# A change to a kernel

A Trainium2 kernel in Tile for eight cores. Each change is traced through the code before it is run; then its result is given, and at the end why.

## The inputs

From the reference program:

~~~python
D_MODEL = 1024
BATCH = 1
SEQ = 512
DEPTH = 2
GRID_W = 64
CTX_LEN = 256
N_MIXERS = 3
N_MOD = 9
D_FF = 2816
MACARON_W = 0.5
NORM_EPS = 1e-6
NEG_INF = -1e9
DA_HEADS = 8
DA_HEAD_DIM = 64
DA_Q_BLOCK = 128
ROPE_BASE = 10000.0
ROPE_PAIRS = DA_HEAD_DIM // 4
NA_HEADS = 16
NA_HEAD_DIM = D_MODEL // NA_HEADS
NA_ROWS = 8
NA_COLS = 16
RW_HEAD = 64
RW_HEADS = D_MODEL // RW_HEAD
RW_DECAY_LORA = 64
RW_AAA_LORA = 64
RW_GATE_LORA = 160
RW_LN_EPS = 64e-5
kernel_name = 'hybrid_diffattn_natten_rwkv7_dit'
_drawn_inputs = setup_float32
def setup_float32(seed: int = 0) -> dict:
    key = jax.random.key(0)
    ks = iter(jax.random.split(key, 48))
    f32 = jnp.float32
    D, F = D_MODEL, D_FF
    n_a, n_b, n_c = [len(range(m, DEPTH, N_MIXERS)) for m in range(N_MIXERS)]
    def nrm(shape, scale):
        return jax.random.normal(next(ks), shape, f32) * scale
    def gain(shape):
        return 1.0 + nrm(shape, 0.05)
    return {
        'x': nrm((BATCH, SEQ, D), 1.0),
        'c': nrm((BATCH, D), 1.0),
        'ctx': nrm((BATCH, CTX_LEN, D), 1.0),
        'c_ctx': nrm((D,), 1.0),
        'ada_w': nrm((DEPTH, D, N_MOD * D), 0.5 * D ** -0.5),
        'ada_b': nrm((DEPTH, N_MOD * D), 0.02),
        'norm_g': gain((DEPTH, 6, D)),
        'ffn_w_in': nrm((DEPTH, 2, D, 2 * F), D ** -0.5),
        'ffn_w_out': nrm((DEPTH, 2, F, D), F ** -0.5),
        'da_w_in': nrm((n_a, D, 3 * D), D ** -0.5),
        'da_w_out': nrm((n_a, D, D), D ** -0.5),
        'da_lambda': nrm((n_a, 4, DA_HEAD_DIM), 0.1),
        'da_subln_g': gain((n_a, 2 * DA_HEAD_DIM)),
        'na_w_in': nrm((n_b, D, 3 * D), D ** -0.5),
        'na_w_out': nrm((n_b, D, D), D ** -0.5),
        'na_rpb': nrm((n_b, NA_HEADS, 2 * NA_ROWS - 1, 2 * NA_COLS - 1), 0.2),
        'rw_mu': jax.random.uniform(next(ks), (n_c, 6, D), f32),
        'rw_w_in': nrm((n_c, D, 3 * D), D ** -0.5),
        'rw_w_out': nrm((n_c, D, D), D ** -0.5),
        'rw_w0': jax.random.uniform(next(ks), (n_c, 2, D), f32, -6.0, -1.0),
        'rw_w1': nrm((n_c, 2, D, RW_DECAY_LORA), D ** -0.5),
        'rw_w2': nrm((n_c, 2, RW_DECAY_LORA, D), 0.1 * RW_DECAY_LORA ** -0.5),
        'rw_a0': nrm((n_c, 2, D), 0.1),
        'rw_a1': nrm((n_c, 2, D, RW_AAA_LORA), D ** -0.5),
        'rw_a2': nrm((n_c, 2, RW_AAA_LORA, D), RW_AAA_LORA ** -0.5),
        'rw_g1': nrm((n_c, D, RW_GATE_LORA), D ** -0.5),
        'rw_g2': nrm((n_c, RW_GATE_LORA, D), RW_GATE_LORA ** -0.5),
        'rw_k_k': 0.85 + nrm((n_c, D), 0.05),
        'rw_k_a': gain((n_c, D)),
        'rw_r_k': nrm((n_c, RW_HEADS, RW_HEAD), 0.1),
        'rw_ln_g': gain((n_c, D)),
        'rw_ln_b': nrm((n_c, D), 0.02),
    }
def setup_float32(seed=0):
    import zlib
    import numpy as np
    out = dict(_drawn_inputs(seed))
    spreads = {}
    factors = {'da_subln_g': 3.453, 'na_rpb': 5.283}
    for name, (base, spread) in spreads.items():
        noise = np.random.default_rng([zlib.crc32(name.encode()), seed]).standard_normal(out[name].shape)
        drawn = base * np.exp(spread * noise) if base else spread * noise
        out[name] = __import__('jax').numpy.asarray(drawn.astype(out[name].dtype))
    for name, factor in factors.items():
        out[name] = (out[name] * factor).astype(out[name].dtype)
    return out
def setup_inputs():
    return {k: jnp.asarray(v).astype(jnp.bfloat16) for k, v in setup_float32(0).items()}
~~~

## The kernel

This version passes the check below.

~~~python
import math
import numpy as np
import ml_dtypes
import concourse.bass as bass
from concourse import mybir
FP = mybir.dt.float32
BF = mybir.dt.bfloat16
ACT = mybir.ActivationFunctionType
ALU = mybir.AluOpType
AX = mybir.AxisListType
GROUPS = [list(range(8))]
EPS = 1e-6
FSH = 352
FCH = [(0, 128), (128, 128), (256, 96)]
LAM_INIT = 0.8 - 0.6 * math.exp(0.0)
WIN0 = [0, 8, 24, 32]
def input_shard_spec():
    ax = ("core_a", "core_b", "hbm")
    return {"x": (None, ax, None), "ctx": (None, ax, None)}
def _bf(a):
    return np.ascontiguousarray(a.astype(np.float32)).astype(ml_dtypes.bfloat16)
def _rope_tables():
    t = np.arange(512)
    pos = np.stack([t // 64, t % 64], axis=0).astype(np.float32)
    freq = (10000.0 ** (-np.arange(16, dtype=np.float32) / 16)).astype(np.float32)
    cos = np.zeros((128, 512), np.float32)
    sin = np.zeros((128, 512), np.float32)
    for p in range(128):
        axis, pair = (p % 64) // 32, p % 16
        ang = pos[axis] * freq[pair]
        cos[p], sin[p] = np.cos(ang), np.sin(ang)
    return cos, sin
def _perm():
    m = np.zeros((128, 128), np.float32)
    for d in range(128):
        if (d % 32) < 16:
            m[d + 16, d] = -1.0
        else:
            m[d - 16, d] = 1.0
    return m
def _window_onehot():
    w = np.zeros((32, 64, 32), np.float32)
    for c in range(64):
        start = min(max(c - 8, 0), 48)
        for k in range(32):
            kc = WIN0[c // 16] + k
            if start <= kc < start + 16:
                w[kc - c + 15, c, k] = 1.0
            else:
                w[31, c, k] = -1e9
    return w.reshape(32, 2048)
class Kern:
    def __init__(self, tc, ins, outs):
        self.tc, self.nc, self.ins, self.out = tc, tc.nc, ins, outs[0]
    def exchange(self, out, in_, stream, **pat):
        with self.tc.collective(replica_groups=GROUPS, shared_outs=[out], sems=1, stream=stream) as cc:
            inc = cc.remote_dma_broadcast_einops(out, in_, remote_sem=cc.sems[0], **pat)
            cc.wait_inc(cc.sems[0], inc, acquire=[out])
    def plan_loads(self):
        self.todo, self.have, self.gate, self.slots, self.tag_of, self.stop = [], {}, None, {}, {}, ("wo", 0)
        self.plan_ada("p", 0, 0, 384)
        self.plan_win(0, 0)
        self.plan_wout(0, 0)
        self.plan_ada("q", 0, 3072, 768)
        self.plan_qkv("da", 0)
        self.plan_wo("da", 0)
        self.plan_win(0, 1)
        self.plan_wout(0, 1)
        self.plan_ada("r", 1, 0, 1152)
        self.plan_win(1, 0)
        self.plan_wout(1, 0)
        self.plan_qkv("na", 1)
        self.plan_wo("na", 1)
        self.plan_win(1, 1)
        self.plan_wout(1, 1)
    def plan(self, key, shape, tag, bufs, pieces):
        self.slots.setdefault(tag, bufs)
        def first():
            self.slots[tag] -= 1
            self.tag_of[key] = tag
            self.have[key] = self.wp.tile(shape, BF, name=tag, tag=tag, bufs=bufs)
        for i, f in enumerate(pieces):
            self.todo.append((key, tag, first if i == 0 else None, f))
    def after_gate(self, d):
        if self.gate is not None:
            self.tc.add_manual_dep(d.ins, self.gate.ins.name, mybir.DependencyInfo(mybir.DependencyClass.Sync, mybir.DependencyReason.DATA), reason="paced load")
    def pop(self, i=0):
        key, tag, first, f = self.todo.pop(i)
        if first:
            first()
        o, src = f(self.have[key])
        self.after_gate(self.nc.sync.dma_start(out=o, in_=src))
    def tick(self, inst, n=1):
        self.gate = inst
        for _ in range(n):
            seen = set()
            for i, (key, tag, first, f) in enumerate(self.todo):
                if key == self.stop:
                    return
                if key not in seen and (first is None or (self.slots[tag] > 0 and tag not in seen)):
                    self.pop(i)
                    break
                seen |= {key, tag}
            else:
                return
    def done(self, *keys):
        for k in keys:
            self.slots[self.tag_of[k]] += 1
    def need(self, *keys):
        while True:
            i = next((i for i, t in enumerate(self.todo) if t[0] in keys), None)
            if i is None:
                break
            self.pop(i)
        r = [self.have[k] for k in keys]
        return r if len(r) > 1 else r[0]
    def plan_win(self, l, i):
        src = self.ins["ffn_w_in"][l, i].rearrange("(k p) f -> p k f", p=128)
        pc = []
        for k in range(0, 8, 4):
            for s in range(2):
                pc.append(lambda t, s=s, k=k: (t[:, k : k + 4, s, :], src[:, k : k + 4, bass.ds(self.pid * FSH + s * 2816, FSH)]))
        self.plan(("win", l, i), [128, 8, 2, FSH], "win", 2, pc)
    def plan_wout(self, l, i):
        src = self.ins["ffn_w_out"][l, i].rearrange("(r j) d -> j r d", j=FSH)
        for c, (o, n) in enumerate(FCH):
            self.plan(("wout", l, i, c), [128, 8, 1024], "wout", 5, [
                lambda t, h=h, o=o, n=n: (t[0:n, 2 * h : 2 * h + 2, :], src[o : o + n, 2 * h : 2 * h + 2, :]) for h in range(4)])
    def plan_qkv(self, name, l):
        src = self.ins[name + "_w_in"][0].rearrange("(k p) f -> p k f", p=128)
        self.plan(("wqkv", l), [128, 8, 3, 128], "wqkv", 1, [
            lambda t, s=s: (t[:, :, s, :], src[:, :, bass.ds(self.pid * 128 + s * 1024, 128)]) for s in range(3)])
    def plan_wo(self, name, l):
        srco = self.ins[name + "_w_out"][0].rearrange("(r p) d -> p r d", p=128)
        self.plan(("wo", l), [128, 8, 1024], "wout", 5, [
            lambda t, h=h: (t[:, 2 * h : 2 * h + 2, :], srco[:, 2 * h : 2 * h + 2, :]) for h in range(4)])
    def plan_ada(self, tag, l, off, per):
        src = self.ins["ada_w"][l].rearrange("(k p) f -> p k f", p=128)
        for j in range(0, per, 384):
            self.plan(("ada", tag, j // 384), [128, 8, 384], "ada", 3, [
                lambda t, j=j, k=k: (t[:, k : k + 4, :], src[:, k : k + 4, bass.ds(self.pid * per + off + j, 384)]) for k in (0, 4)])
    def ada_mm(self, nw, tag, bias, M, between=None):
        nc = self.nc
        ws = [self.need(("ada", tag, j)) for j in range(nw)]
        n = 3 * nw
        ps = self.ps.tile([128, 16, 2], FP, name="adaps", tag="st")
        for i in range(n):
            for k in range(8):
                o = 128 * (i % 3)
                nc.tensor.matmul(ps[:, i, :], ws[i // 3][:, k, o : o + 128], self.cT[:, k, :], start=(k == 0), stop=(k == 7))
        mine = self.cp.tile([128, n, 2], FP, name="adam" + tag)
        with self.tc.high_priority():
            nc.vector.tensor_copy(mine[:], ps[:, 0:n, :])
        self.done(*[("ada", tag, j) for j in range(nw)])
        every = self.cp.tile([128, 8, n, 2], FP, name="adae" + tag)
        self.exchange(every[:], mine[:], "m", repeat="R p n t -> S p R n t")
        if between:
            between()
        nc.vector.tensor_tensor(
            out=M, in0=every[:].rearrange("p r n t -> p (r n) t"),
            in1=bias.unsqueeze(2).to_broadcast([128, 8 * n, 2]), op=ALU.add)
    def derive(self, l, s, coef):
        nc, M, g = self.nc, self.M[l], self.gT
        A = self.cp.tile([128, 8, 2], FP, name=f"A{l}{s}")
        G = self.cp.tile([128, 8, 2], FP, name=f"G{l}{s}")
        m = lambda j: M[:, 8 * j : 8 * j + 8, :]
        gb = lambda j: g[:, 6 * l + j, :].unsqueeze(2).to_broadcast([128, 8, 2])
        nc.vector.scalar_tensor_tensor(out=A[:], in0=m(3 * s + 1), scalar=1.0, in1=gb(2 * s), op0=ALU.add, op1=ALU.mult)
        nc.vector.scalar_tensor_tensor(out=G[:], in0=m(3 * s + 2), scalar=coef, in1=gb(2 * s + 1), op0=ALU.mult, op1=ALU.mult)
        return A, m(3 * s), G
    def rsqrt(self, out, ms, scale, tag):
        n = ms.shape[-1]
        l = self.sp.tile([128, n], FP, name="lnm", tag="lnm" + tag)
        self.nc.scalar.activation(out=l[:], in_=ms, func=ACT.Ln, scale=scale, bias=self.eps[:])
        return self.nc.scalar.activation(out=out, in_=l[:], func=ACT.Exp, scale=-0.5)
    def rstd(self, sq, n, tag):
        nc = self.nc
        ss = self.ps.tile([128, 512], FP, name="ss", tag="st")
        for k in range(8):
            nc.tensor.matmul(ss[:, 0:n], self.ones1024[:], sq[:, k, :], start=(k == 0), stop=(k == 7))
        r = self.sp.tile([128, n], BF, name="rstd", tag="rstd" + tag)
        self.rsqrt(r[:], ss[:, 0:n], 1.0, tag)
        return r[:].unsqueeze(1).to_broadcast([128, 4, n])
    def bc(self, v, t, n):
        return v[:, :, t : t + 1].to_broadcast([128, v.shape[1], n])
    def square(self, st, src):
        sq = self.sp.tile([128, 8, st["n"]], BF, name="sq", tag="sq" + st["name"], bufs=1)
        self.nc.scalar.activation(out=sq[:, 0:4, :], in_=src[:, 0:4, :], func=ACT.Square)
        self.nc.scalar.activation(out=sq[:, 4:8, :], in_=src[:, 4:8, :], func=ACT.Square)
        return sq
    def start(self, st, s, late=False):
        if st["s"] == s:
            return
        st["s"] = s
        nc, h, n, t, nm = self.nc, st["h"], st["n"], st["t"], st["name"]
        nx = 2 if nm == "x" else 1
        with self.tc.high_priority():
            sq = self.square(st, h)
            ha = h
            if not late:
                ha = self.sp.tile([128, 8, n], BF, name="ha", tag="ha" + nm)
                nc.vector.tensor_tensor(out=ha[:], in0=h[:], in1=self.bc(self.mods[s][0], t, n), op=ALU.mult)
            rb = self.rstd(sq, n, nm)
            u = self.sp.tile([128, 8, n], BF, name="u", tag="u" + nm, bufs=1)
            st["ug"] = []
            step = 8 // nx
            for i in range(nx):
                for k in range(i * step, i * step + step, 4):
                    q = slice(k, k + 4)
                    ui = nc.vector.tensor_tensor(out=u[:, q, :], in0=ha[:, q, :], in1=rb, op=ALU.mult)
                    if not late:
                        ui = nc.vector.tensor_tensor(out=u[:, q, :], in0=u[:, q, :], in1=st["B"][s][:, q, :], op=ALU.add)
                ug = self.xp.tile([128, 8, step, n], BF, name="ug", tag=f"ug{nm}{i}")
                self.exchange(ug[:], u[:, i * step : i * step + step, :], nm + str(i), repeat="R p k f -> S p R k f")
                st["ug"].append(ug)
        st["u_i"] = ui
    def modulate(self, st, s):
        A, B, _ = self.mods[s]
        t = st["t"]
        for k in range(8):
            v = self.ug(st, k)
            self.nc.vector.tensor_scalar(out=v, in0=v, scalar1=A[:, k, t : t + 1], scalar2=B[:, k, t : t + 1], op0=ALU.mult, op1=ALU.add)
    def ug(self, st, k):
        step = 8 // len(st["ug"])
        return st["ug"][k // step][:, :, k % step, :]
    def post(self, st, y, G, out=None):
        nc, h, n, t = self.nc, st["h"], st["n"], st["t"]
        nm = st["name"]
        with self.tc.high_priority():
            sq = self.square(st, y)
            yg = self.sp.tile([128, 8, n], BF, name="yg", tag="ha" + nm)
            nc.vector.tensor_tensor(out=yg[:], in0=y, in1=self.bc(G, t, n), op=ALU.mult)
            rb = self.rstd(sq, n, nm)
            o = h if out is None else out
            for k in (0, 4):
                q = slice(k, k + 4)
                nc.vector.tensor_tensor(out=yg[:, q, :], in0=yg[:, q, :], in1=rb, op=ALU.mult)
                nc.vector.tensor_tensor(out=o[:, q, :], in0=h[:, q, :], in1=yg[:, q, :], op=ALU.add)
    def prep(self, s, sts):
        self.mods[s] = self.derive(s[0], s[1], 1.0 if s[1] == 1 else 0.5)
        for st in sts:
            n, t, nm = st["n"], st["t"], st["name"]
            bx = self.sp.tile([128, 8, n], BF, name="Bx", tag="Bx" + nm)
            self.nc.gpsimd.tensor_copy(bx[:], self.bc(self.mods[s][1], t, n))
            st["B"][s] = bx
    def mm1(self, st, w, lo=0, hi=3, hooks={}, ticks=1):
        nc, n, nm = self.nc, st["n"], st["name"]
        N = 8 * n
        hm = self.hm[nm]
        if lo == 0:
            st["hg"] = [None, None]
        for c in range(lo, hi):
            o, m = FCH[c]
            for s in range(2):
                ps = self.half()
                for k in range(8):
                    mm = nc.tensor.matmul(ps[0:m, 0:N], w[:, k, s, o : o + m], self.ug(st, k), start=(k == 0), stop=(k == 7))
                if s == 0:
                    e = self.sp.tile([128, N], FP, name="sg", tag="sg" + nm)
                    a = ps[0:m, 0:N]
                    nc.scalar.activation(out=e[0:m, :], in_=a, func=ACT.Exp, scale=-1.0)
                    nc.scalar.activation(out=e[0:m, :], in_=e[0:m, :], func=ACT.Ln, bias=1.0)
                    nc.scalar.activation(out=e[0:m, :], in_=e[0:m, :], func=ACT.Exp, scale=-1.0)
                    nc.vector.tensor_tensor(out=e[0:m, :], in0=a, in1=e[0:m, :], op=ALU.mult)
                if s or nm == "x":
                    self.tick(mm, ticks)
                if 2 * c + s in hooks:
                    hooks[2 * c + s]()
            nc.vector.tensor_tensor(
                out=hm[c // 2][0:m, :, c % 2, :], in0=ps[0:m, 0:N].rearrange("p (r f) -> p r f", r=8),
                in1=e[0:m, :].rearrange("p (r f) -> p r f", r=8), op=ALU.mult)
            if c:
                g = self.xp.tile([128, 8, 3 - c, n], BF, name="hg", tag=f"hg{nm}{c}")
                self.exchange(g[:], hm[c // 2][:], nm + str(c - 1), rearrange="R p S c f -> S p R c f")
                st["hg"][c // 2] = g
    def mm2(self, st, wk, lo=0, hi=24, hooks={}, ticks=()):
        nc, n = self.nc, st["n"]
        if lo == 0:
            st["y"] = self.ps.tile([128, 8, 64], FP, name="y", tag="y")
        y = st["y"]
        for j in range(lo, hi):
            c, r = divmod(j, 8)
            m = FCH[c][1]
            w = self.need(wk + (c,))
            for d in range(8):
                mm = nc.tensor.matmul(y[:, d, 0:n], w[0:m, r, 128 * d : 128 * d + 128], st["hg"][c // 2][0:m, r, c % 2, :],
                                      start=(j == 0 and d == 0), stop=(j == 23 and d == 7))
            if j % 8 == 7 and st["last"]:
                self.done(wk + (c,))
            if j in ticks:
                self.tick(mm)
            if j in hooks:
                hooks[j]()
        return y[:, :, 0:n]
    def half(self):
        return self.pb.tile([128, 512], FP, name="half", tag="half", bufs=4, offset=0)
    def big(self, dims=(2, 512)):
        return self.pb.tile([128, *dims], FP, name="big", tag="big", bufs=2, offset=0)
    def new_y(self):
        return self.ps.tile([128, 8, 64], FP, name="y", tag="y")
    def proj_T(self, ps, w, s, st, ticks=0):
        for k in range(8):
            mm = self.nc.tensor.matmul(ps, w[:, k, s, :], self.ug(st, k), start=(k == 0), stop=(k == 7))
        self.tick(mm, ticks)
    def proj_V(self, V, slot, w, st):
        nc, n = self.nc, st["n"]
        g = 128 // n
        nch = 8 // g
        ps = self.ps.tile([128, 4, 128], FP, name="vps", tag="y")
        for i in range(nch):
            for k in range(8):
                for q in range(g):
                    nc.tensor.matmul(ps[n * q : n * q + n, i, :], self.ug(st, k)[:, g * i + q, :], w[:, k, 2, :], start=(k == 0), stop=(k == 7))
        nc.scalar.copy(out=V[:, slot : slot + nch, :], in_=ps[:, 0:nch, :])
    def window_V(self, V, slot, w, st):
        nc = self.nc
        ps = self.ps.tile([128, 512], FP, name="vT", tag="y")
        self.proj_T(ps[:], w, 2, st)
        vw = self.ap.tile([128, 4, 8, 32], BF, name="vw", tag="vw")
        src = ps[:].rearrange("p (r c) -> p r c", r=8)
        def copies():
            for b in range(4):
                eng = nc.vector.tensor_copy if b % 2 else nc.scalar.copy
                eng(out=vw[:, b], in_=src[:, :, WIN0[b] : WIN0[b] + 32])
        def turn():
            pt = self.ps.tile([128, 8, 128], BF, name="vt", tag="st")
            flat = vw[:].rearrange("p b r c -> p (b r c)")
            for j in range(8):
                nc.tensor.transpose(pt[:, j, :], flat[:, 128 * j : 128 * j + 128], self.ident[:])
            nc.vector.tensor_copy(V[:, slot : slot + 8, :], pt[:])
        return copies, turn
    def out_proj(self, st, og, wo, y):
        nc, n = self.nc, st["n"]
        for r in range(8):
            for d in range(8):
                nc.tensor.matmul(y[:, d, 0:n], wo[:, r, 128 * d : 128 * d + 128], og[:, r, :],
                                 start=(r == 0 and d == 0), stop=(r == 7 and d == 7))
        return y[:, :, 0:n]
    def rope(self, ps, scale, dst, between=None):
        nc = self.nc
        raw = self.sp.tile([128, 512], BF, name="raw", tag="raw")
        nc.scalar.activation(out=raw[:], in_=ps, func=ACT.Copy, scale=scale)
        if between:
            between()
        rot = self.half()
        nc.tensor.matmul(rot[:], self.perm[:], raw[:], start=True, stop=True)
        t1 = self.sp.tile([128, 512], BF, name="t1", tag="t1", bufs=1)
        nc.vector.tensor_tensor(out=t1[:], in0=raw[:], in1=self.cos[:], op=ALU.mult)
        t2 = self.sp.tile([128, 512], FP, name="t2", tag="sgx")
        nc.vector.tensor_tensor(out=t2[:], in0=rot[:], in1=self.sin[:], op=ALU.mult)
        nc.vector.tensor_tensor(out=dst, in0=t1[:], in1=t2[:], op=ALU.add)
    def softmax(self, S, nk, j, tag, nm, sm):
        nc = self.nc
        nc.vector.tensor_reduce(out=nm[:, j : j + 1], in_=S, axis=AX.X, op=ALU.max, negate=True)
        p = self.sp.tile([128, 768], BF, name="p", tag=f"p{j}")
        nc.scalar.activation(out=p[:, 0:nk], in_=S, func=ACT.Exp, bias=nm[:, j : j + 1], scale=1.0, accum_out=sm[:, j : j + 1])
        return p
    def diag(self, c, j, scalar2=None):
        d = self.sp.tile([128, 128], BF, name="dg", tag=f"dg{j}")
        self.nc.gpsimd.tensor_scalar(out=d[:], in0=self.ident[:], scalar1=c[:, j : j + 1], scalar2=scalar2, op0=ALU.mult,
                                     **({} if scalar2 is None else {"op1": ALU.mult}))
        return d
    def da_scores(self, qT, qo, kT, nk, ticks):
        nc = self.nc
        ps_ = []
        sm = self.sp.tile([128, 2], FP, name="sm", tag="sm")
        nm = self.sp.tile([128, 2], FP, name="nmax", tag="nmax")
        for j in range(2):
            S = self.big((1024,))
            lo = slice(64 * j, 64 * j + 64)
            for a in range(0, nk, 512):
                b = min(a + 512, nk)
                mm = nc.tensor.matmul(S[:, a:b], qT[lo, qo : qo + 128], kT[lo, a:b], start=True, stop=True)
            ps_.append(self.softmax(S[:, 0:nk], nk, j, "p", nm, sm))
        self.tick(mm, ticks)
        c = self.sp.tile([128, 2], FP, name="cs", tag="cs")
        nc.vector.reciprocal(out=c[:], in_=sm[:])
        return ps_, [self.diag(c, 0), self.diag(c, 1, self.nlam[:])]
    def da_turn(self, pd, nch):
        nc, (p, dg) = self.nc, pd
        pts = self.sp.tile([128, 8, 128], BF, name="pts", tag="pts")
        for a in range(0, nch, 3):
            b = min(a + 3, nch)
            pt = self.ps.tile([128, 4, 128], FP, name="pt", tag="st")
            for c in range(a, b):
                for j in range(2):
                    nc.tensor.matmul(pt[:, c - a, :], p[j][:, 128 * c : 128 * c + 128], dg[j][:], start=(j == 0), stop=(j == 1))
            (nc.vector.tensor_copy if a == 0 else nc.scalar.copy)(out=pts[:, a:b, :], in_=pt[:, 0 : b - a, :])
        return pts
    def da_values(self, pts, V, nch, O, oo):
        nc = self.nc
        for c in range(nch):
            nc.tensor.matmul(O[:, oo : oo + 128], pts[:, c, :], V[:, c, :], start=(c == 0), stop=(c == nch - 1))
    def pipeline(self, scores, n, turn, values, hooks={}, between=()):
        pcs = [scores(0)]
        for f in between[:1]:
            f()
        pcs.append(scores(1))
        for f in between[1:]:
            f()
        for t in range(n):
            pts = turn(pcs[t])
            if t + 2 < n:
                pcs.append(scores(t + 2))
            if t in hooks:
                hooks[t]()
            values(t, pts)
    def da_norm(self, st, Os):
        nc, n, nm = self.nc, st["n"], st["name"]
        nt = 8 * n // 128
        ob = self.sp.tile([128, nt, 128], BF, name="obn", tag="obn" + nm, bufs=1)
        for i, O in enumerate(Os):
            ss = self.sp.tile([128, 2], FP, name="oss", tag="oss")
            for t in range(2):
                sq = self.sp.tile([128, 128], BF, name="osq", tag="osq")
                nc.scalar.activation(out=sq[:], in_=O[:, 128 * t : 128 * t + 128], func=ACT.Square, accum_out=ss[:, t : t + 1])
            r = self.sp.tile([128, 2], FP, name="orstd", tag="orstd")
            self.rsqrt(r[:], ss[:], 1.0 / 128, "o")
            for t in range(2):
                nc.vector.tensor_scalar(out=ob[:, 2 * i + t, :], in0=O[:, 128 * t : 128 * t + 128], scalar1=r[:, t : t + 1], scalar2=None, op0=ALU.mult)
        return ob
    def da_send(self, st, ob):
        nc, n, nm = self.nc, st["n"], st["name"]
        nt = 8 * n // 128
        pt = self.ps.tile([128, 4, 128], BF, name="opt", tag="st")
        for t in range(nt):
            nc.tensor.transpose(pt[:, t, :], ob[:, t, :], self.ident[:])
        om = self.sp.tile([128, 8, n], BF, name="om", tag="om" + nm, bufs=1)
        nc.vector.tensor_scalar(out=om[:].rearrange("p r f -> p (r f)"), in0=pt[:, 0:nt, :].rearrange("p t q -> p (t q)"), scalar1=self.subg[:], scalar2=None, op0=ALU.mult)
        return self.gather_o(st, om)
    def gather_o(self, st, om):
        n, nm = st["n"], st["name"]
        og = self.xp.tile([128, 8, n], BF, name="og", tag="og" + nm)
        self.exchange(og[:], om[:], nm + "0", rearrange="R p S f -> S p R f")
        return og
    def diff_attention(self, sc, sx, s, yx):
        nc = self.nc
        G = self.mods[s][2]
        nxt = (0, 2)
        w = self.need(("wqkv", 0))
        kT = self.ap.tile([128, 768], BF, name="kT", tag="kT")
        qTc = self.ap.tile([128, 256], BF, name="qTc", tag="qTc")
        qTx = self.ap.tile([128, 512], BF, name="qTx", tag="qTx")
        V = self.ap.tile([128, 10, 128], BF, name="V", tag="V")
        pk, pq = self.half(), self.half()
        self.proj_T(pk[:, 0:256], w, 1, sc)
        self.proj_T(pq[:, 0:256], w, 0, sc)
        nc.vector.tensor_copy(kT[:, 0:256], pk[:, 0:256])
        nc.scalar.activation(out=qTc[:], in_=pq[:, 0:256], func=ACT.Copy, scale=0.125)
        self.start(sx, s)
        self.tick(sx["u_i"], 4)
        self.proj_V(V, 0, w, sc)
        Oc = [self.ps.tile([128, 512], FP, name="O", tag="y")]
        self.pipeline(lambda t: self.da_scores(qTc, 128 * t, kT, 256, 2), 2, lambda pd: self.da_turn(pd, 2), lambda t, p: self.da_values(p, V, 2, Oc[0], 128 * t))
        obc = self.da_norm(sc, Oc)
        pk, pq = self.half(), self.half()
        self.proj_T(pk[:], w, 1, sx, 2)
        ogc = self.da_send(sc, obc)
        self.proj_T(pq[:], w, 0, sx, 2)
        self.rope(pk[:], 1.0, kT[:, 256:768])
        self.rope(pq[:], 0.125, qTx[:], lambda: self.proj_V(V, 2, w, sx))
        self.done(("wqkv", 0))
        wo = self.need(("wo", 0))
        self.post(sc, self.out_proj(sc, ogc, wo, self.new_y()), G)
        Ox = []
        def values(t, p):
            if t % 2 == 0:
                Ox.append(self.ps.tile([128, 512], FP, name="O", tag="y"))
            self.da_values(p, V, 6, Ox[-1], 128 * (t % 2))
        self.pipeline(lambda t: self.da_scores(qTx, 128 * t, kT, 768, (4, 4, 2, 0)[t]), 4, lambda pd: self.da_turn(pd, 6), values,
                      {0: lambda: self.start(sc, nxt)})
        w_in = self.need(("win", 0, 1))
        obx = self.da_norm(sx, Ox)
        og = []
        self.mm1(sc, w_in, 0, 2, {2: lambda: og.append(self.da_send(sx, obx))})
        self.mm1(sc, w_in, 2, 3)
        yx = self.out_proj(sx, og[0], wo, self.new_y())
        self.done(("wo", 0))
        wk = ("wout", 0, 1)
        self.mm2(sc, wk, 0, 16, {3: lambda: self.post(sx, yx, G), 15: lambda: self.start(sx, nxt)})
        self.mm2(sc, wk, 16, 24)
    def na_scores(self, b, qT, kT):
        nc = self.nc
        w0 = WIN0[b]
        kx = kT[:, 256:768].rearrange("p (r c) -> p r c", r=8)
        S = self.big()
        for h in range(2):
            nc.tensor.matmul(S[:, h, 256:512], self.ident[:], self.bias[:, b, h, :], start=True, stop=False)
        for h in range(2):
            lo = slice(64 * h, 64 * h + 64)
            q = qT[lo, b, :, :].rearrange("p r c -> p (r c)")
            nc.tensor.matmul(S[:, h, 0:256], q, kT[lo, 0:256], start=False, stop=False)
            mm = nc.tensor.matmul(S[:, h, 256:512], q, kx[lo, :, w0 : w0 + 32], start=False, stop=True)
        self.tick(mm)
        nm = self.sp.tile([128, 2], FP, name="nmax", tag="nmax")
        sm = self.sp.tile([128, 2], FP, name="sm", tag="sm")
        p = [self.softmax(S[:, h, :], 512, h, "p", nm, sm) for h in range(2)]
        c = self.sp.tile([128, 2], FP, name="cs", tag="cs")
        nc.vector.reciprocal(out=c[:], in_=sm[:])
        return p, [self.diag(c, 0), self.diag(c, 1)]
    def na_turn(self, pd):
        nc, (p, dg) = self.nc, pd
        pts = self.sp.tile([128, 8, 128], BF, name="pts", tag="pts")
        for h in range(2):
            pt = self.ps.tile([128, 4, 128], FP, name="pt", tag="st")
            for c in range(4):
                nc.tensor.matmul(pt[:, c, :], p[h][:, 128 * c : 128 * c + 128], dg[h][:], start=True, stop=True)
            (nc.vector.tensor_copy if h == 0 else nc.scalar.copy)(out=pts[:, 4 * h : 4 * h + 4, :], in_=pt[:])
        return pts
    def na_values(self, b, pts, V, O):
        nc = self.nc
        for c in range(4):
            slot = c if c < 2 else 2 * b + c
            for h in range(2):
                lo = slice(64 * h, 64 * h + 64)
                nc.tensor.matmul(O[lo, 128 * b : 128 * b + 128], V[:, slot, 64 * h : 64 * h + 64], pts[:, 4 * h + c, :], start=(c == 0), stop=(c == 3))
    def na_attention(self, sc, sx, s, yx):
        nc = self.nc
        w = self.need(("wqkv", 1))
        kT = self.ap.tile([128, 768], BF, name="kT", tag="kT")
        qT = self.ap.tile([128, 4, 8, 16], BF, name="qT", tag="qTx")
        V = self.ap.tile([128, 10, 128], BF, name="V", tag="V")
        pk = self.half()
        self.proj_T(pk[:, 0:256], w, 1, sc)
        nc.vector.tensor_copy(kT[:, 0:256], pk[:, 0:256])
        self.start(sx, s)
        self.proj_V(V, 0, w, sc)
        pk, pq = self.half(), self.half()
        self.proj_T(pk[:], w, 1, sx)
        self.proj_T(pq[:], w, 0, sx)
        nc.vector.tensor_copy(kT[:, 256:768], pk[:])
        nc.scalar.activation(out=qT[:], in_=pq[:].rearrange("p (r b c) -> p b r c", r=8, b=4), func=ACT.Copy, scale=0.125)
        copies, vturn = self.window_V(V, 2, w, sx)
        O = self.ps.tile([128, 512], FP, name="O", tag="y")
        self.done(("wqkv", 1))
        self.pipeline(lambda b: self.na_scores(b, qT, kT), 4, self.na_turn, lambda b, p: self.na_values(b, p, V, O), between=(copies, vturn))
        wo = self.need(("wo", 1))
        om = self.sp.tile([128, 8, 64], BF, name="om", tag="omx", bufs=1)
        nc.vector.tensor_copy(om[:].rearrange("p r (b c) -> p b r c", b=4), O[:].rearrange("p (b r c) -> p b r c", b=4, r=8))
        og = self.gather_o(sx, om)
        y = self.out_proj(sx, og, wo, self.new_y())
        self.done(("wo", 1))
        self.post(sx, y, self.mods[s][2])
    def na_bias_table(self):
        nc, pid = self.nc, self.pid
        rp = self.cp.tile([32, 32], BF, name="rp")
        nc.vector.memset(rp[:], 1.0)
        self.after_gate(nc.sync.dma_start(out=rp[0:30, 0:31], in_=self.ins["na_rpb"][0].rearrange("h a b -> (h a) b")[bass.ds(pid * 30, 30), :]))
        pt = self.ps.tile([32, 32], BF, name="rpt", tag="st")
        nc.tensor.transpose(pt[:], rp[:], self.ident[0:32, 0:32])
        rpT = self.cp.tile([32, 32], BF, name="rpT")
        nc.vector.tensor_copy(rpT[:], pt[:])
        oh = self.wp.tile([32, 2048], BF, name="oh", tag="ada", bufs=3)
        nc.sync.dma_start(out=oh[:], in_=nc.inline_tensor(_bf(_window_onehot()), name="window_onehot")[:])
        return rpT, oh
    def na_bias(self, rpT, oh):
        nc = self.nc
        tt = self.wp.tile([32, 2048], BF, name="tt", tag="ada", bufs=3)
        for i in range(2):
            ps = self.big((1024,))
            for j in range(2):
                nc.tensor.matmul(ps[0:32, 512 * j : 512 * j + 512], rpT[:], oh[:, 1024 * i + 512 * j : 1024 * i + 512 * j + 512], start=True, stop=True)
            (nc.vector.tensor_copy if i else nc.scalar.copy)(out=tt[:, 1024 * i : 1024 * i + 1024], in_=ps[0:32, :])
        T = self.dp.tile([2, 64, 15, 32], BF, name="T")
        for h in range(2):
            nc.sync.dma_start(out=T[h].rearrange("c a k -> a c k"), in_=tt[15 * h : 15 * h + 15, :].rearrange("a (c k) -> a c k", c=64))
        self.bias = self.cp.tile([128, 4, 2, 256], BF, name="bias")
        for r in range(8):
            for h in range(2):
                nc.sync.dma_start(
                    out=self.bias[16 * r : 16 * r + 16, :, h, :],
                    in_=T[h].rearrange("(b c) a k -> c b (a k)", b=4)[:, :, 32 * (7 - r) : 32 * (15 - r)])
    def da_consts(self):
        nc, ins, cp = self.nc, self.ins, self.cp
        self.perm = cp.tile([128, 128], BF, name="perm")
        self.after_gate(nc.sync.dma_start(out=self.perm[:], in_=nc.inline_tensor(_bf(_perm()), name="rope_perm")[:]))
        cos, sin = _rope_tables()
        self.cos = cp.tile([128, 512], BF, name="cos")
        self.after_gate(nc.sync.dma_start(out=self.cos[:], in_=nc.inline_tensor(_bf(cos), name="rope_cos")[:]))
        self.sin = cp.tile([128, 512], BF, name="sin")
        self.after_gate(nc.sync.dma_start(out=self.sin[:], in_=nc.inline_tensor(_bf(sin), name="rope_sin")[:]))
        lv = cp.tile([128, 4, 64], BF, name="lv")
        self.after_gate(nc.sync.dma_start(out=lv[:], in_=ins["da_lambda"][0].partition_broadcast(128)))
        sg = cp.tile([128, 1], BF, name="sg")
        self.after_gate(nc.sync.dma_start(out=sg[:], in_=ins["da_subln_g"][0].rearrange("(p o) -> p o", o=1)))
        return lv, sg
    def da_lam(self, lv, sg):
        nc, cp = self.nc, self.cp
        self.subg = cp.tile([128, 1], FP, name="subg")
        nc.vector.tensor_scalar(out=self.subg[:], in0=sg[:], scalar1=1.0 - LAM_INIT, scalar2=None, op0=ALU.mult)
        lp = cp.tile([128, 2, 64], FP, name="lp")
        nc.vector.tensor_tensor(out=lp[:], in0=lv[:, 0:4:2, :], in1=lv[:, 1:4:2, :], op=ALU.mult)
        ls = cp.tile([128, 2], FP, name="ls")
        nc.vector.tensor_reduce(out=ls[:], in_=lp[:], axis=AX.X, op=ALU.add)
        le = cp.tile([128, 2], FP, name="le")
        nc.scalar.activation(out=le[:], in_=ls[:], func=ACT.Exp)
        lam = cp.tile([128, 1], FP, name="lam")
        nc.vector.scalar_tensor_tensor(out=lam[:], in0=le[:, 0:1], scalar=LAM_INIT, in1=le[:, 1:2], op0=ALU.add, op1=ALU.subtract)
        self.nlam = cp.tile([128, 1], FP, name="nlam")
        nc.vector.tensor_scalar(out=self.nlam[:], in0=lam[:], scalar1=-1.0, scalar2=None, op0=ALU.mult)
    def run(self):
        tc, nc, ins = self.tc, self.nc, self.ins
        MS = bass.MemoryType
        import contextlib
        with contextlib.ExitStack() as es:
            pool = lambda name, bufs, **k: es.enter_context(tc.tile_pool(name=name, bufs=bufs, **k))
            self.cp = pool("const", 1)
            self.wp = pool("w", 1)
            self.xp = pool("x", 1)
            self.sp = pool("s", 2)
            self.ap = pool("a", 1)
            self.ps = pool("ps", 2, space=MS.PSUM)
            self.pb = pool("pb", 2, space=MS.PSUM)
            self.dp = pool("d", 1, space=MS.DRAM)
            with tc.manual_schedule(engines={mybir.EngineType.PE}):
                self.body()
    def body(self):
        tc, nc, ins, cp = self.tc, self.nc, self.ins, self.cp
        self.pid = pid = nc.partition_id()
        nc.scalar.preload_act_table_set("natural_log_exp_and_others")
        self.ident = cp.tile([128, 128], BF, name="ident")
        nc.sync.dma_start(out=self.ident[:], in_=nc.inline_tensor(_bf(np.eye(128)), name="identity")[:])
        cr = self.wp.tile([32, 1024], BF, name="cr", tag="ada", bufs=3)
        nc.scalar.dma_start(out=cr[:], in_=ins["ctx"][0])
        crow = cp.tile([16, 128], BF, name="crow")
        nc.sync.dma_start(out=crow[0:8, :], in_=ins["c"][0].rearrange("(k p) -> k p", p=128))
        nc.sync.dma_start(out=crow[8:16, :], in_=ins["c_ctx"].rearrange("(k p) -> k p", p=128))
        xr = self.wp.tile([64, 1024], BF, name="xr", tag="ada", bufs=3)
        nc.scalar.dma_start(out=xr[:], in_=ins["x"][0])
        self.plan_loads()
        self.need(("ada", "p", 0))
        self.pop()
        self.pop()
        grow = cp.tile([96, 128], BF, name="grow")
        nc.scalar.dma_start(out=grow[:], in_=ins["norm_g"].rearrange("l j (k p) -> (l j k) p", p=128))
        brow = cp.tile([72, 2, 128], BF, name="brow")
        nc.scalar.dma_start(out=brow[:], in_=ins["ada_b"].rearrange("l (m p) -> m l p", p=128))
        self.ones1024 = cp.tile([128, 128], BF, name="ones1024")
        nc.vector.memset(self.ones1024[:], 1.0 / 1024)
        self.eps = cp.tile([128, 1], FP, name="eps")
        nc.vector.memset(self.eps[:], EPS)
        self.hm = {}
        for nm, n in (("c", 32), ("x", 64)):
            self.hm[nm] = []
            for i in range(2):
                t = cp.tile([128, 8, 2 - i, n], BF, name=f"hm{nm}{i}")
                if i:
                    nc.gpsimd.memset(t[96:128], 0.0)
                self.hm[nm].append(t)
        crs = cp.tile([16, 128], BF, name="crs")
        ce = cp.tile([16, 128], FP, name="ce")
        nc.scalar.activation(out=ce[:], in_=crow[:], func=ACT.Exp, scale=-1.0)
        nc.scalar.activation(out=ce[:], in_=ce[:], func=ACT.Ln, bias=1.0)
        nc.scalar.activation(out=ce[:], in_=ce[:], func=ACT.Exp, scale=-1.0)
        nc.vector.tensor_tensor(out=crs[:], in0=ce[:], in1=crow[:], op=ALU.mult)
        pt = self.ps.tile([128, 16], BF, name="cps", tag="st")
        nc.tensor.transpose(pt[:], crs[:], self.ident[0:16, 0:16])
        self.cT = cp.tile([128, 8, 2], BF, name="cT")
        nc.vector.tensor_copy(self.cT[:].rearrange("p k t -> p t k"), pt[:].rearrange("p (t k) -> p t k", t=2))
        sc = {"name": "c", "n": 32, "t": 1, "s": None, "B": {}, "last": False}
        sx = {"name": "x", "n": 64, "t": 0, "s": None, "B": {}, "last": True}
        self.mods = {}
        def gains():
            self.start(sx, (0, 0), late=True)
            self.tick(sx["u_i"], 12)
            self.gT = cp.tile([128, 12, 8], FP, name="gT")
            pt = self.ps.tile([128, 96], BF, name="gps", tag="st")
            nc.tensor.transpose(pt[:], grow[:], self.ident[0:96, 0:96])
            nc.vector.tensor_copy(self.gT[:].rearrange("p j k -> p (j k)"), pt[:])
            for l in range(2):
                pt = self.ps.tile([128, 72], BF, name="bps", tag="st")
                nc.tensor.transpose(pt[:], brow[:, l, :], self.ident[0:72, 0:72])
                nc.vector.tensor_copy(bT[:, l, :], pt[:])
        def rows(st, row):
            n = st["n"]
            pt = self.ps.tile([128, 8, 64], BF, name="hps", tag="st")
            for k in range(8):
                nc.tensor.transpose(pt[:, k, 0:n], row[:, 128 * k : 128 * k + 128], self.ident[0:n, 0:n])
            st["h"] = self.sp.tile([128, 8, n], FP, name="h", tag="h" + st["name"], bufs=1)
            nc.vector.tensor_copy(st["h"][:], pt[:, :, 0:n])
        rows(sc, cr)
        rows(sx, xr)
        self.start(sc, (0, 0), late=True)
        self.tick(sc["u_i"], 2)
        self.M = [cp.tile([128, 72, 2], FP, name=f"M{l}") for l in range(2)]
        bT = cp.tile([128, 2, 72], FP, name="bT")
        self.ada_mm(1, "p", bT[:, 0, 0:24], self.M[0][:, 0:24, :], gains)
        self.mods[(0, 0)] = self.derive(0, 0, 0.5)
        self.modulate(sc, (0, 0))
        self.modulate(sx, (0, 0))
        s = (0, 0)
        w = self.need(("win", 0, 0))
        wk = ("wout", 0, 0)
        G = self.mods[s][2]
        self.mm1(sc, w)
        self.mm1(sx, w)
        self.done(("win", 0, 0))
        def ada_q():
            self.ada_mm(2, "q", bT[:, 0, 24:72], self.M[0][:, 24:72, :])
            self.prep((0, 1), [sx])
            self.prep((0, 2), [sc, sx])
        def next_c():
            self.start(sc, (0, 1), late=True)
            self.stop = None
            self.tick(sc["u_i"], 4)
            self.modulate(sc, (0, 1))
        yc = self.mm2(sc, wk)
        yx = self.mm2(sx, wk, 0, 24, {3: lambda: self.post(sc, yc, G), 7: ada_q, 13: next_c})
        self.post(sx, yx, G)
        consts = self.da_consts()
        self.da_lam(*consts)
        self.diff_attention(sc, sx, (0, 1), yx)
        s = (0, 2)
        self.ada_mm(3, "r", bT[:, 1, :], self.M[1][:])
        self.prep((1, 0), [sc, sx])
        w = self.need(("win", 0, 1))
        G = self.mods[s][2]
        self.mm1(sx, w, 0, 3, {0: lambda: self.post(sc, sc["y"][:, :, 0:32], G), 2: lambda: self.start(sc, (1, 0))}, ticks=2)
        self.done(("win", 0, 1))
        yx = self.mm2(sx, ("wout", 0, 1), ticks=(7, 11, 15, 19))
        s = (1, 0)
        w = self.need(("win", 1, 0))
        wk = ("wout", 1, 0)
        G1 = self.mods[s][2]
        self.mm1(sc, w, 0, 3, {0: lambda: self.post(sx, yx, G), 3: lambda: self.start(sx, (1, 0))}, ticks=0)
        self.prep((1, 1), [sc, sx])
        self.mm2(sc, wk, 0, 16, ticks=(7, 15))
        self.mm1(sx, w, 0, 1, ticks=2)
        yc = self.mm2(sc, wk, 16, 24)
        bias = []
        self.mm1(sx, w, 1, 3, {2: lambda: self.post(sc, yc, G1), 3: lambda: bias.extend(self.na_bias_table()), 4: lambda: self.start(sc, (1, 1))}, ticks=2)
        self.done(("win", 1, 0))
        yx = self.mm2(sx, wk, ticks=(11, 15))
        self.post(sx, yx, G1)
        self.na_bias(*bias)
        self.prep((1, 2), [sx])
        self.na_attention(sc, sx, (1, 1), yx)
        s = (1, 2)
        self.start(sx, s)
        self.mm1(sx, self.need(("win", 1, 1)))
        yx = self.mm2(sx, ("wout", 1, 1))
        hb = self.sp.tile([128, 8, 64], BF, name="hb", tag="raw")
        self.post(sx, yx, self.mods[s][2], out=hb)
        dst = self.out[0].rearrange("(r t) f -> t r f", r=8)
        for i, eng in ((0, nc.sync), (1, nc.scalar)):
            pt = self.ps.tile([64, 4, 128], BF, name="ops", tag="st")
            for k in range(4):
                nc.tensor.transpose(pt[:, k, :], hb[:, 4 * i + k, :], self.ident[:])
            ob = self.sp.tile([64, 512], BF, name="ob", tag="pts")
            nc.vector.tensor_copy(ob[:], pt[:].rearrange("p k f -> p (k f)"))
            oe = self.wp.tile([64, 8, 512], BF, name="oe", tag="win", bufs=2)
            self.exchange(oe[:], ob[:], f"x{i}", repeat="R p f -> S p R f")
            eng.dma_start(out=dst[:, :, 512 * i : 512 * i + 512], in_=oe[:])
def kernel(tc, ins, outs):
    Kern(tc, ins, outs).run()
~~~

## The check

Each version is built for the chip and then run in the instruction-level simulator with its race detector on. The run must end, and the outputs must be finite and agree with the reference within bounds. A version can fail by a data race, a semaphore race, a deadlock, NaN or inf, wrong values, a read of memory that it has not written, or a refusal by the build. The simulator fills memory that was never written with NaN and refuses most reads of bytes that still belong to an earlier tile. Tile gives a tile its slot at its first write; tiles of one tag take their slots in the order in which the code first writes them, while other ready work may be reordered; a deadlock over slots is found when the kernel is built. The race detector takes semaphore waits and drains, with what follows from them, as order. Queue order serves between TensorE's matmuls and transposes, except in the row-tile case below; on another engine it does not order a compute instruction's write after an earlier compute instruction's read, whatever the distance. It also counts as data races, when nothing orders them, two engines on one PSUM bank and 32-partition quadrant, reads included; two matmuls from different row tiles of one tiling mode into one bank and quadrant; and two Pool instructions in which different Q7 cores both read or both write the same 16 partitions, the cores being counted from each operand's start partition. A wait on an engine's compute instruction covers its earlier compute instructions. Most reads of SBUF or PSUM bytes last written under another tensor's name are refused, padding included.

## Change 1, to the kernel above

~~~diff
--- before.py
+++ after.py
@@ -57,6 +57,7 @@
             inc = cc.remote_dma_broadcast_einops(out, in_, remote_sem=cc.sems[0], **pat)
             cc.wait_inc(cc.sems[0], inc, acquire=[out])
     def plan_loads(self):
+        self.flight = []
         self.todo, self.have, self.gate, self.slots, self.tag_of, self.stop = [], {}, None, {}, {}, ("wo", 0)
         self.plan_ada("p", 0, 0, 384)
         self.plan_win(0, 0)
@@ -89,7 +90,11 @@
         if first:
             first()
         o, src = f(self.have[key])
-        self.after_gate(self.nc.sync.dma_start(out=o, in_=src))
+        d = self.nc.sync.dma_start(out=o, in_=src)
+        self.after_gate(d)
+        if len(self.flight) >= 2 and self.gate is not None:
+            self.tc.add_manual_dep(d.ins, self.flight[-2].ins.name, mybir.DependencyInfo(mybir.DependencyClass.Sync, mybir.DependencyReason.DATA), reason="two loads in flight")
+        self.flight.append(d)
     def tick(self, inst, n=1):
         self.gate = inst
         for _ in range(n):
@@ -156,9 +161,10 @@
         self.exchange(every[:], mine[:], "m", repeat="R p n t -> S p R n t")
         if between:
             between()
-        nc.vector.tensor_tensor(
-            out=M, in0=every[:].rearrange("p r n t -> p (r n) t"),
-            in1=bias.unsqueeze(2).to_broadcast([128, 8 * n, 2]), op=ALU.add)
+        with self.tc.high_priority():
+            nc.vector.tensor_tensor(
+                out=M, in0=every[:].rearrange("p r n t -> p (r n) t"),
+                in1=bias.unsqueeze(2).to_broadcast([128, 8 * n, 2]), op=ALU.add)
     def derive(self, l, s, coef):
         nc, M, g = self.nc, self.M[l], self.gT
         A = self.cp.tile([128, 8, 2], FP, name=f"A{l}{s}")
@@ -217,9 +223,10 @@
     def modulate(self, st, s):
         A, B, _ = self.mods[s]
         t = st["t"]
-        for k in range(8):
-            v = self.ug(st, k)
-            self.nc.vector.tensor_scalar(out=v, in0=v, scalar1=A[:, k, t : t + 1], scalar2=B[:, k, t : t + 1], op0=ALU.mult, op1=ALU.add)
+        with self.tc.high_priority():
+            for k in range(8):
+                v = self.ug(st, k)
+                self.nc.vector.tensor_scalar(out=v, in0=v, scalar1=A[:, k, t : t + 1], scalar2=B[:, k, t : t + 1], op0=ALU.mult, op1=ALU.add)
     def ug(self, st, k):
         step = 8 // len(st["ug"])
         return st["ug"][k // step][:, :, k % step, :]
@@ -237,12 +244,13 @@
                 nc.vector.tensor_tensor(out=yg[:, q, :], in0=yg[:, q, :], in1=rb, op=ALU.mult)
                 nc.vector.tensor_tensor(out=o[:, q, :], in0=h[:, q, :], in1=yg[:, q, :], op=ALU.add)
     def prep(self, s, sts):
-        self.mods[s] = self.derive(s[0], s[1], 1.0 if s[1] == 1 else 0.5)
-        for st in sts:
-            n, t, nm = st["n"], st["t"], st["name"]
-            bx = self.sp.tile([128, 8, n], BF, name="Bx", tag="Bx" + nm)
-            self.nc.gpsimd.tensor_copy(bx[:], self.bc(self.mods[s][1], t, n))
-            st["B"][s] = bx
+        with self.tc.high_priority():
+            self.mods[s] = self.derive(s[0], s[1], 1.0 if s[1] == 1 else 0.5)
+            for st in sts:
+                n, t, nm = st["n"], st["t"], st["name"]
+                bx = self.sp.tile([128, 8, n], BF, name="Bx", tag="Bx" + nm)
+                self.nc.gpsimd.tensor_copy(bx[:], self.bc(self.mods[s][1], t, n))
+                st["B"][s] = bx
     def mm1(self, st, w, lo=0, hi=3, hooks={}, ticks=1):
         nc, n, nm = self.nc, st["n"], st["name"]
         N = 8 * n
@@ -349,33 +357,45 @@
         t2 = self.sp.tile([128, 512], FP, name="t2", tag="sgx")
         nc.vector.tensor_tensor(out=t2[:], in0=rot[:], in1=self.sin[:], op=ALU.mult)
         nc.vector.tensor_tensor(out=dst, in0=t1[:], in1=t2[:], op=ALU.add)
-    def softmax(self, S, nk, j, tag, nm, sm):
-        nc = self.nc
-        nc.vector.tensor_reduce(out=nm[:, j : j + 1], in_=S, axis=AX.X, op=ALU.max, negate=True)
+    def softmax(self, S, nk, j, nm, sm, max=True):
+        nc = self.nc
+        if max:
+            nc.vector.tensor_reduce(out=nm[:, j : j + 1], in_=S, axis=AX.X, op=ALU.max, negate=True)
         p = self.sp.tile([128, 768], BF, name="p", tag=f"p{j}")
         nc.scalar.activation(out=p[:, 0:nk], in_=S, func=ACT.Exp, bias=nm[:, j : j + 1], scale=1.0, accum_out=sm[:, j : j + 1])
         return p
-    def diag(self, c, j, scalar2=None):
+    def diag(self, c, j):
         d = self.sp.tile([128, 128], BF, name="dg", tag=f"dg{j}")
-        self.nc.gpsimd.tensor_scalar(out=d[:], in0=self.ident[:], scalar1=c[:, j : j + 1], scalar2=scalar2, op0=ALU.mult,
-                                     **({} if scalar2 is None else {"op1": ALU.mult}))
+        if j:
+            self.nc.scalar.activation(out=d[:], in_=self.ident[:], func=ACT.Copy, scale=c[:, j : j + 1])
+        else:
+            self.nc.vector.tensor_scalar(out=d[:], in0=self.ident[:], scalar1=c[:, j : j + 1], scalar2=None, op0=ALU.mult)
         return d
     def da_scores(self, qT, qo, kT, nk, ticks):
         nc = self.nc
         ps_ = []
         sm = self.sp.tile([128, 2], FP, name="sm", tag="sm")
         nm = self.sp.tile([128, 2], FP, name="nmax", tag="nmax")
-        for j in range(2):
-            S = self.big((1024,))
-            lo = slice(64 * j, 64 * j + 64)
-            for a in range(0, nk, 512):
-                b = min(a + 512, nk)
-                mm = nc.tensor.matmul(S[:, a:b], qT[lo, qo : qo + 128], kT[lo, a:b], start=True, stop=True)
-            ps_.append(self.softmax(S[:, 0:nk], nk, j, "p", nm, sm))
+        if nk <= 256:
+            S = self.half()
+            for j in range(2):
+                lo = slice(64 * j, 64 * j + 64)
+                mm = nc.tensor.matmul(S[:, 256 * j : 256 * j + nk], qT[lo, qo : qo + 128], kT[lo, 0:nk], start=True, stop=True)
+            nc.vector.tensor_reduce(out=nm[:], in_=S[:].rearrange("p (j k) -> p j k", j=2)[:, :, 0:nk], axis=AX.X, op=ALU.max, negate=True)
+            ps_ = [self.softmax(S[:, 256 * j : 256 * j + nk], nk, j, nm, sm, False) for j in range(2)]
+        else:
+            for j in range(2):
+                S = self.big((1024,))
+                lo = slice(64 * j, 64 * j + 64)
+                for a in range(0, nk, 512):
+                    b = min(a + 512, nk)
+                    mm = nc.tensor.matmul(S[:, a:b], qT[lo, qo : qo + 128], kT[lo, a:b], start=True, stop=True)
+                ps_.append(self.softmax(S[:, 0:nk], nk, j, nm, sm))
         self.tick(mm, ticks)
         c = self.sp.tile([128, 2], FP, name="cs", tag="cs")
         nc.vector.reciprocal(out=c[:], in_=sm[:])
-        return ps_, [self.diag(c, 0), self.diag(c, 1, self.nlam[:])]
+        nc.vector.tensor_tensor(out=c[:, 1:2], in0=c[:, 1:2], in1=self.nlam[:], op=ALU.mult)
+        return ps_, [self.diag(c, 0), self.diag(c, 1)]
     def da_turn(self, pd, nch):
         nc, (p, dg) = self.nc, pd
         pts = self.sp.tile([128, 8, 128], BF, name="pts", tag="pts")
@@ -494,7 +514,7 @@
         self.tick(mm)
         nm = self.sp.tile([128, 2], FP, name="nmax", tag="nmax")
         sm = self.sp.tile([128, 2], FP, name="sm", tag="sm")
-        p = [self.softmax(S[:, h, :], 512, h, "p", nm, sm) for h in range(2)]
+        p = [self.softmax(S[:, h, :], 512, h, nm, sm) for h in range(2)]
         c = self.sp.tile([128, 2], FP, name="cs", tag="cs")
         nc.vector.reciprocal(out=c[:], in_=sm[:])
         return p, [self.diag(c, 0), self.diag(c, 1)]
@@ -702,13 +722,13 @@
         def next_c():
             self.start(sc, (0, 1), late=True)
             self.stop = None
+            self.gate = sc["u_i"]
+            self.da_lam(*self.da_consts())
             self.tick(sc["u_i"], 4)
             self.modulate(sc, (0, 1))
         yc = self.mm2(sc, wk)
         yx = self.mm2(sx, wk, 0, 24, {3: lambda: self.post(sc, yc, G), 7: ada_q, 13: next_c})
         self.post(sx, yx, G)
-        consts = self.da_consts()
-        self.da_lam(*consts)
         self.diff_attention(sc, sx, (0, 1), yx)
         s = (0, 2)
         self.ada_mm(3, "r", bT[:, 1, :], self.M[1][:])
~~~

### Trace

1. Hunks in diff order.
- `plan_loads`: adds the list `self.flight`.
- `pop`: each paced load gets a Sync dependency on the load two places earlier. All are sync-queue DMAs into tags `win`, `wout`, `wqkv`, `ada`.
- `ada_mm`: the add into `M` moves under `high_priority`.
- `modulate`: the eight in-place `tensor_scalar` writes on `ug` move under `high_priority`.
- `prep`: `derive` and the Pool copies into `Bx` move under `high_priority`.
- `softmax`: the unused `tag` is dropped, and a `max` flag can skip the reduce into `nm`.
- `diag`: moves from Pool to VectorE (j=0) and ScalarE (j=1), and `scalar2` is gone.
- `da_scores`: for `nk <= 256` both score blocks share one `half` tile, 512 fp32 wide, instead of two `big` tiles. `c[:, 1:2]` is multiplied by `nlam` in place.
- `na_scores`: the call follows the new signature.
- `next_c` and `body`: `da_consts` and `da_lam` move from after the last `post` to hook 13 of `mm2`, with `self.gate` set first.

2. `self.flight` and its dependency. Does any load wait on a later one? `flight[-2]` is read before `self.flight.append(d)`, so the n-th load depends on load n-2. The first loads, before any tick, find `self.gate` None and get no edge, yet are appended. The first paced load, in `self.tick(sc["u_i"], 2)`, depends on one of those. Every edge points backward in code order.

A slot cycle through the new edges would need an earlier load that waits, through a slot, on a later load. `tick` begins a tile only when `self.slots[tag] > 0`, which counts `done` calls made after the readers were written. `need` can pop without that test. The first such trip with paced loads is `need(("win", 0, 0))`; "win" has two slots and this is its first tile. No forward edge appears on these lines.

3. `ada_mm`, `modulate`, `prep` under priority. Can an operand be read before it is written? `M` is written from `every`, which `exchange` fills and acquires in `cc.wait_inc(..., acquire=[out])`. `derive` reads `M` and `gT` as tile operands, so both are tracked. In `modulate` each `v` is both input and output, and `ug` was acquired by its exchange. Priority alters the choice among ready work only, so the tracked dependencies close this.

4. The moved constants. Are `nlam`, `subg`, `cos`, `sin` and `perm` written before they are read? Hook 13 of the first x `mm2` runs in Python before `diff_attention`, and `da_lam` writes `self.nlam` and `self.subg` there. The gate is `sc["u_i"]`, a VectorE instruction written by the `start` just above. Neither that instruction nor anything it waits for needs these constants, so no cycle arises. Inline names such as `rope_cos` are still created once.

5. `diag` operands. j=0: VectorE reads `ident` in SBUF with an fp32 [128,1] scalar `c[:, 0:1]`, and writes bf16 SBUF. j=1: ScalarE Copy with `scale=c[:, 1:2]`; an ACTIVATE takes a per-partition scale pointer. All start at partition 0. The value for j=1 is ident × (1/sum × nlam), equal to the former two multiplies apart from rounding. In `na_scores`, `diag(c, 1)` had no `scalar2` and is unchanged in value. The in-place `tensor_tensor` on `c[:, 1:2]` is a same-engine read after the reciprocal's write; Tile tracks it.

6. `da_scores` with `nk = 256`, in values. Calls: `da_scores(qTc, 128 * t, kT, 256, 2)` for t=0,1. `S` is [128,512] fp32, 2048 bytes per partition, which is exactly one bank. Trip j=0 writes columns 0–255, trip j=1 columns 256–511. Both have `start=True`, and the second clears the written-bits of the whole bank. Does that damage the first block? Only bits are cleared, and no later matmul accumulates there, so the data of j=0 stands. The reduce views `p (j k)` as [128,2,256] and writes `nm` [128,2], one negated maximum per j. `softmax(..., False)` then reads that column as its bias. Values are right.

7. The same two matmuls, in order. The operands are `qT[lo, qo : qo + 128]` and `kT[lo, 0:nk]`, with `lo` = 0–63 for j=0 and 64–127 for j=1. The contraction therefore has K=64, and the row position follows the start partition: row tile 0 first, row tile 64 next, of one tiling mode. Outputs start at partition 0 and cover all 128 partitions, so both touch all four quadrants of the single bank of `S`.

Is there a wait between them? The loop body holds only the matmul:
`mm = nc.tensor.matmul(S[:, 256 * j : 256 * j + nk], ...)`
The reduce comes after the loop, and `self.tick` later still. The second matmul needs `qTc` and `kT[:, 0:256]`, which the first already needed, and `S`, whose slot the first has taken. Nothing makes TensorE wait for completion of the first.

Does queue order serve? Not here. The Trainium skill's PSUM page says different row tiles may not access one PSUM bank at the same time and that software must synchronise them; it measured the collision error at four or more fp32 columns per matmul. These have 256. The TensorE page describes matmuls on distinct row groups running concurrently, starting about 4 ns apart. Disjoint columns do not help, since the conflict goes by bank and quadrant.

8. Comparison with the removed form. Before, each j took `self.big((1024,))`, two banks of its own, so row tile 0 and row tile 64 wrote different banks. In `na_scores`, h=0 writes `S[:, 0, :]` and h=1 writes `S[:, 1, :]`, again two banks. The x calls with nk=768 keep `big`. Only the context branch puts both row tiles in one bank.

9. Remaining check: ScalarE and VectorE on `S`. The two Exp reads follow the reduce through `nm`, and both run on ScalarE, so those accesses are ordered. The conflict in step 7 is the only unordered pair found.

10. Weighing. The build has no visible reason to refuse or deadlock. The first context call, t=0 in `diff_attention`, issues matmuls from row tiles 0 and 64 back to back into one bank and all four quadrants with no wait. TensorE follows its written order under `manual_schedule`, so the pair meets on every schedule. The forecast is a reported data race on PSUM, ahead of any comparison of values.

Verdict before the run: it fails with a data race (chance of passing: 4 in 100).

### Result

The version failed with a data race.

~~~text
concourse.bass_interp.WorkerRaceCondition: Worker process crashed during simulation: 1 (exit code 1), 2 (exit code 1), 3 (exit code 1), 4 (exit code 1), 5 (exit code 1), 6 (exit code 1)
Worker 1 raised bass_rust.PsumBankConflict: PSUM bank conflict (core 0): PE WRITE(half_1194) and the earlier PE WRITE(half_1194) both use PSUM bank 6, partitions 0-31, and nothing orders them: the earlier instruction is PE instruction #1402 and engine PE is only synchronized with PE instructions through #1256. PSUM collision: two Tensor Engine matmuls from different row tiles (stationary operands at SBUF partitions 0 and 64, tiling mode 64x128) write the same PSUM bank quadrant (partitions 0-127 and 0-127) without ordering. The PE array runs different row tiles of one tiling mode concurrently; [cut]
Prior Instruction I-1195 :  PE Matmult wait:S[DVE_88]>=79 out=[dt.float32@half_1194_set:[[512, 128], [1, 256]]] in=[dt.bfloat16@kT_1063_set:[[768, 64], [1, 256]], dt.bfloat16@qTc_1064_set:[[256, 64], [1, 128]]] start_tensor_calc=True stop_tensor_calc=True tile_size=(64, 128) tile_position=(0, 0) ldweights=False  layer=timed_kernel
Current Instruction I-1196 :  PE Matmult out=[dt.float32@half_1194_set+256:[[512, 128], [1, 256]]] in=[dt.bfloat16@kT_1063_set+49152:[[768, 64], [1, 256]], dt.bfloat16@qTc_1064_set+16384:[[256, 64], [1, 128]]] start_tensor_calc=True stop_tensor_calc=True tile_size=(64, 128) tile_position=(64, 0) ldweights=False  update:S[PE_88]+=2 layer=timed_kernel
Prior Instruction Traceback:
File "kernel.py", line 775, in kernel
Kern(tc, ins, outs).run()
File "kernel.py", line 636, in run
self.body()
File "kernel.py", line 732, in body
self.diff_attention(sc, sx, (0, 1), yx)
File "kernel.py", line 474, 
~~~

## Trying a fix

Step 7 found this: `half_1194`, bank 6, takes I-1195 (stationary at partition 0) and I-1196 (partition 64), mode 64x128, unordered. A repair must supply one bank per row tile. `self.big()`, as in `na_scores`, does so and keeps the joint reduce; no other printed place slips.

~~~diff
--- before.py
+++ after.py
@@ -378,10 +378,10 @@
         nm = self.sp.tile([128, 2], FP, name="nmax", tag="nmax")
         if nk <= 256:
-            S = self.half()
+            S = self.big()
             for j in range(2):
                 lo = slice(64 * j, 64 * j + 64)
-                mm = nc.tensor.matmul(S[:, 256 * j : 256 * j + nk], qT[lo, qo : qo + 128], kT[lo, 0:nk], start=True, stop=True)
-            nc.vector.tensor_reduce(out=nm[:], in_=S[:].rearrange("p (j k) -> p j k", j=2)[:, :, 0:nk], axis=AX.X, op=ALU.max, negate=True)
-            ps_ = [self.softmax(S[:, 256 * j : 256 * j + nk], nk, j, nm, sm, False) for j in range(2)]
+                mm = nc.tensor.matmul(S[:, j, 0:nk], qT[lo, qo : qo + 128], kT[lo, 0:nk], start=True, stop=True)
+            nc.vector.tensor_reduce(out=nm[:], in_=S[:, :, 0:nk], axis=AX.X, op=ALU.max, negate=True)
+            ps_ = [self.softmax(S[:, j, 0:nk], nk, j, nm, sm, False) for j in range(2)]
         else:
             for j in range(2):
~~~

Each row tile now writes its own 2 KiB bank of a `[128, 2, 512]` tile, so the pair no longer meets. The reduce reads only written columns and gives one maximum per block. PSUM stays at two `big` slots over four `half` slots, and each context call takes one `big` where the passing kernel took two. The remaining risk is a fault in later code that the early stop hid, such as the paced loads; the traced dependencies make that unlikely. Chance of passing: 88 in 100.

The patched version passed the check.

The run confirms that giving each row tile its own bank clears the race, and that nothing hidden behind it failed the check; the patched version was not run on a chip. The patch cures the fault by placement and puts no wait between the two matmuls. The try's sentence that a repair must supply one bank per row tile is too strict: a wait that orders the second matmul after the first has completed would also serve. It keeps the shared tile and the joint reduce, and gives up only the one-bank packing: the context scores draw on two `big` slots instead of four `half` slots. Hunks that no run tested alone are not proven singly.

## Why change 1 failed

The PSUM page of the Trainium skill decides the case: different row tiles must not write one bank and quadrant at the same time, and software has to order them. Before the change the lines were protected by placement rather than by a wait, because each j took its own two-bank `self.big((1024,))`. A chip would be harmed: that page measured error 1004 at four or more fp32 columns per matmul.

The trace in hindsight. The forecast was right, and step 7 decided it. Step 8 adds correctly that the x branch and `na_scores` keep the two row tiles in separate banks. The message's traceback is cut, but its operands bear out step 10's t=0: `qTc_1064_set` has no offset in the first matmul and `+16384` in the second, which is 64 rows of 256 and no column offset, so `qo` is 0.

Step 1 is false at "from after the last `post`": `body` calls `post` again later, up to `out=hb`. The moved lines stood after the `self.post(sx, yx, G)` just before `diff_attention`. Nothing rested on it. Step 2 is false where it names `need(("win", 0, 0))` as the first trip that pops without the slot test: the two `self.pop()` calls and `self.tick(sc["u_i"], 2)` have already issued the four pieces of that tile, so this call pops nothing. The finding that every edge points backward does not depend on it.

The failing run stopped at the race, but the patched version keeps the paced loads, the priorities, the moved constants and the new `diag`, and it passed. Its run bears out the finding of steps 2 to 5 that there is no fault there.

To carry over. When two matmuls that contract different partition ranges are packed into one PSUM tile, work out each one's row tile and bank. Disjoint columns of one bank and quadrant and TensorE queue order do not keep different row tiles of one tiling mode apart.
